# A change to a kernel

A Trainium2 kernel in raw Bass. Each change is traced through the code before it is run; then its result is given, and at the end why.

## The inputs

From the reference program:

~~~python
D_MODEL = 1024
BATCH = 1
SEQ = 512
DEPTH = 2
N_A_LAYERS = DEPTH // 2
N_B_LAYERS = DEPTH - N_A_LAYERS
D_SSM = D_MODEL
SSM_GROUP = 16
N_GROUPS = D_SSM // SSM_GROUP
STATE = 64
N_HEADS = 16
HEAD_DIM = 64
D_ATT = N_HEADS * HEAD_DIM
D_FF = 2816
CONV_W = 3
Q_BLOCK = 128
EPS = 1e-6
DT_MIN = 1e-3
DT_MAX = 1e-1
CTX_LEN = 256
GRID_W = 64
ROPE_BASE = 10000.0
GQA_HEADS = 8
GQA_KV_HEADS = 2
GQA_HEAD_DIM = 64
MLA_HEADS = 8
MLA_Q_RANK = 256
MLA_KV_RANK = 128
MLA_NOPE_DIM = 64
MLA_ROPE_DIM = 32
MLA_V_DIM = 64
ATTN_WIDTH = GQA_HEADS * GQA_HEAD_DIM + MLA_HEADS * MLA_V_DIM
ATTN_SPLITS = (GQA_HEADS * GQA_HEAD_DIM, GQA_KV_HEADS * GQA_HEAD_DIM, GQA_KV_HEADS * GQA_HEAD_DIM,
               MLA_Q_RANK, MLA_KV_RANK, MLA_ROPE_DIM, ATTN_WIDTH)
ATTN_IN = (GQA_HEADS + 2 * GQA_KV_HEADS) * GQA_HEAD_DIM + MLA_Q_RANK + MLA_KV_RANK + MLA_ROPE_DIM + ATTN_WIDTH
HY_WIDTH = D_MODEL
HY_ORDER = 2
HY_SHORT = 3
HY_BANDS = 16
HY_EMB = 1 + 2 * HY_BANDS
HY_FFN = 64
def setup_inputs(seed=0):
    out = dict(first_inputs(seed))
    for name, value in second_inputs(seed + 1).items():
        if name != "x":
            out[name + "_2"] = value
    return out
def setup_inputs(seed=0):
    import zlib
    import numpy as np
    out = dict(_drawn_inputs(seed))
    spreads = {}
    factors = {'norm_mix': 5.403,
     'norm_ffn': 2.794,
     'norm_kv': 5.363,
     'norm_final': 2.871,
     'ssm_a_re': 8.0,
     'ssm_b_re': 3.208,
     'ssm_b_im': 3.172,
     'ssm_c_re': 3.218,
     'ssm_c_im': 3.164,
     'ffn_conv_b': 8.0,
     'ctx_2': 3.129,
     'ada_b_2': 4.483,
     'norm_w_2': 4.952,
     'attn_q_norm_2': 8.0,
     'attn_k_norm_2': 8.0,
     'mla_q_norm_2': 8.0,
     'mla_kv_norm_2': 8.0,
     'hy_conv_b_2': 21.495,
     'hy_ffn_b1_2': 4.393,
     'hy_ffn_b2_2': 3.472,
     'hy_freq_2': 8.0}
    for name, (base, spread) in spreads.items():
        noise = np.random.default_rng([zlib.crc32(name.encode()), seed]).standard_normal(out[name].shape)
        drawn = base * np.exp(spread * noise) if base else spread * noise
        out[name] = __import__('jax').numpy.asarray(drawn.astype(out[name].dtype))
    for name, factor in factors.items():
        out[name] = (out[name] * factor).astype(out[name].dtype)
    return out
~~~

## The kernel

This version passes the check below. Parts that the changes do not touch are left out, as marked.

~~~python
from contextlib import ExitStack
import numpy as np
import concourse.bass as bass
from concourse import mybir
ALU = mybir.AluOpType
ACT = mybir.ActivationFunctionType
AX = mybir.AxisListType
F32 = mybir.dt.float32
P = 128
D = 1024
KT = D // P
L = 512
LC = 256
LA = LC + L
F = 2816
FT = F // P
# ... lines 17 to 23 left out
PANEL = 8 * 256
# ... lines 25 to 32 left out
COLS = {}
# ... lines 34 to 38 left out
    COLS[_name] = _n
    _n += _w
NCOLS = _n
MATS = {n: i for i, n in enumerate(("ident", "ones", "negtri", "negones", "blk", "rope", "ropem", "later"))}
def build(nc, A, out, dbg=None):
    ctx = ExitStack()
    with ctx:
# ... lines 46 to 49 left out
        X = sb("X", KT * L)[:, :].rearrange("p (k t) -> p k t", k=KT)
# ... lines 51 to 54 left out
        cols = sb("cols", NCOLS)
        sq = sb("sq", 4 * L)
        rms = sb("rms", L)
        scr = sb("scr", 4 * L)
        ada = sb("ada", 2 * 48)
        small = sb("small", 640)
        masks = ctx.enter_context(nc.sbuf_tensor("masks", [P, 2, P], mybir.dt.bfloat16))
        big = sb("big", 29760)
        psum = ctx.enter_context(nc.psum_tensor("psum", [P, 8, 512], F32))
        spec = nc.dram_tensor("spec", [2, 2, 2, P, 2048], F32, kind="Internal").ap()
        def mat(n):
            return mats[:, MATS[n] * P:(MATS[n] + 1) * P]
        def col(n, i=0, r=P):
            return cols[0:r, COLS[n] + i:COLS[n] + i + 1]
        bank_full = [sem(f"bank_full{b}") for b in range(8)]
        bank_free = [sem(f"bank_free{b}") for b in range(8)]
# ... lines 71 to 80 stand in the diff
        turn = [0]
        def take(pe, key, bank=None, n=1, release=None):
            if bank is None:
                bank = turn[0] % 8
                turn[0] += 1
            for r in {last_release[b] for b in range(bank, bank + n)} - {None}:
                pe.wait_ge(*r)
            filled[bank] += 1
            if release is None:
                freed[bank] += 1
                release = (bank_free[bank], freed[bank])
            for b in range(bank, bank + n):
                last_release[b] = release
            assert key not in tile, key
            tile[key] = (bank, filled[bank], release)
            return psum[:, bank:bank + n, :] if n > 1 else psum[:, bank, :]
        def ps(key, n=1):
            b = tile[key][0]
            return psum[:, b:b + n, :] if n > 1 else psum[:, b, :]
        def full(key):
            return bank_full[tile[key][0]], tile[key][1]
        def free(key):
            return tile[key][2]
        def fills(ins, key):
            ins.then_inc(bank_full[tile[key][0]], 1)
        def frees(ins, key):
            ins.then_inc(bank_free[tile[key][0]], 1)
        loads, occupant, loaded = [], [None] * SLOTS, [0] * SLOTS
        def panel(pe, src, kts, width=256):
            s = len(loads) % SLOTS
            loads.append([src, s, kts * width, occupant[s]])
            occupant[s] = None
            loaded[s] += 16
            pe.wait_ge(slot_full[s], loaded[s])
            return s, ring[:, s * PANEL:s * PANEL + kts * width].rearrange("p (k n) -> p k n", k=kts)
        def panel_done(s, after):
            occupant[s] = after
# ... lines 118 to 120 left out
        def bigv(at, w):
            return big[:, at:at + w]
# ... lines 123 to 137 left out
        A8 = sq[:, 1728:1856].rearrange("p (a r g) -> p a r g", a=2, r=2)
        CC = scr[:, 0:1024].rearrange("p (r g h) -> p r g h", r=2, g=GH)
        CT = scr[:, 1024:2048].rearrange("p (r g h) -> p r g h", r=2, g=GH)
        BRAW = bigv(P2, 1024).rearrange("p (r g h) -> p r g h", r=2, g=GH)
        BTMP = bigv(P2 + 1024, 1024).rearrange("p (r g h) -> p r g h", r=2, g=GH)
# ... lines 143 to 148 stand in the diff
        Q = bigv(12288, 4096).rearrange("p (k t) -> p k t", k=KT)
        O = bigv(16384, 4096).rearrange("p (k t) -> p k t", k=KT)
        ZW = 1280
# ... lines 152 to 171 left out
        Z0 = bigv(0, 4096).rearrange("p (k t) -> p k t", k=KT)
        Z1 = bigv(4096, 4096).rearrange("p (k t) -> p k t", k=KT)
        Z2 = bigv(8192, 4096).rearrange("p (k t) -> p k t", k=KT)
        ZT = Hb[:, :].rearrange("p (s n) -> p s n", s=4)
        YW = bigv(12288, 4096).rearrange("p (f a n) -> p f a n", f=2, a=4)
        DFT = bigv(16384, 4096)
        FWDC = DFT[:, 0:1024].rearrange("p (s k) -> p s k", s=4)
        FWDS = DFT[:, 1024:2048].rearrange("p (s k) -> p s k", s=4)
        INVC = DFT[:, 2048:3072].rearrange("p (f t) -> p f t", f=2)
        INVS = DFT[:, 3072:4096].rearrange("p (f t) -> p f t", f=2)
        SPEC = [bigv(20480 + 2048 * i, 2048) for i in range(2)]
        CS = bigv(24576, 2048).rearrange("p (a n) -> p a n", a=2)
        PD = bigv(26624, 2048)
        PO = scr[:, 0:2048]
        OCS = sq[:, 0:1024].rearrange("p (a n) -> p a n", a=2)
# ... lines 187 to 192 stand in the diff
        HID = sq[:, 0:1024].rearrange("p (a t) -> p a t", a=2)
        EMB = sq[:, 1024:1536]
        ARG = sq[:, 1536:2048]
        INVN = small[:, 600:616]
# ... lines 197 to 214 left out
        def _(pe):
# ... lines 216 to 230 left out
            def lin(name, w, nb, src, kts=KT, wait=None, n=L, ms=2, x_base=None):
                for p_ in range(nb):
                    s, wp = panel(pe, w[p_][:, :], kts)
# ... lines 234 to 247 left out
            for nb in range(4):
                s, wp = panel(pe, A["ssm_w_in"][nb][:, :], KT)
# ... lines 250 to 284 left out
            for t in range(8):
# ... lines 286 to 292 left out
                for r in range(2):
                    for g_ in range(4):
                        for gh in range(2):
                            c0 = (r * 4 + g_) * 64
# ... lines 297 to 300 left out
            for t in range(16):
                key = ("K", t)
                o = take(pe, key)
                if t == 0:
                    pe.wait_ge(S["ca_ready"], 1)
                for g_ in range(4):
                    g = 4 * t + g_
                    h0, gi = 64 * (g // GH), g % GH
                    for r, ca in enumerate((CAR, CAI)):
                        i = pe.matmul(o[0:16, g_ * P:(g_ + 1) * P], BB[h0:h0 + 64, r, gi, :],
# ... lines 311 to 330 stand in the diff
                o = take(pe, key)
                if t == 0:
                    pe.wait_ge(S["x_states"], 1)
# ... lines 334 to 357 left out
            lin("glu", A["ssm_w_glu"], 8, lambda k: YT[:, k, :], wait=yt_wait)
            def ffn(l):
                norm(f"ffn{l}")
                lin(f"up{l}", A[f"ffn_w_up{l}"], FT, lambda k: H[:, k, :], wait=h_wait)
                nh[0] += 8
                for nb in range(4):
                    keys = [(f"down{l}", 2 * nb + m) for m in range(2)]
                    os_ = [take(pe, k_, release=x_release(8 + 16 * l, k_[1])) for k_ in keys]
                    for kc in range(3):
                        kn = min(8, FT - 8 * kc)
                        s, wp = panel(pe, A[f"ffn_w_down{l}"][nb][:, kc * PANEL:kc * PANEL + kn * 256], kn)
                        for m in range(2):
                            for k in range(kn):
                                kk = 8 * kc + k
                                if nb == 0 and m == 0:
                                    pe.wait_ge(*free((f"up{l}", 2 * kk + 1)))
                                i = pe.matmul(os_[m], wp[:, k, m * P:(m + 1) * P], FA[:, kk, :], start=kk == 0,
                                              stop=kk == FT - 1)
                            if kc == 2:
# ... lines 377 to 385 stand in the diff
                for tp in range(2):
                    key = ("v", nb, tp)
                    o = take(pe, key)
                    for t_ in range(2):
                        for k in range(KT):
# ... lines 391 to 397 left out
            lin("q", A["attn_w_q"], 4, lambda k: H[:, k, :], wait=h_wait)
# ... lines 399 to 461 left out
            s, wp = panel(pe, A["in_kv"][0][:, :], KT)
# ... lines 463 to 479 left out
            s, wp = panel(pe, A["in_ckv"][0][:, :], KT, width=160)
# ... lines 481 to 497 left out
            s, wp = panel(pe, A["mla_w_uq"][0][:, :], 2, width=768)
# ... lines 499 to 505 left out
            s, wp = panel(pe, A["mla_w_ukv"][0][:, :], 1, width=1024)
# ... lines 507 to 527 left out
            def sm_scores(n):
# ... lines 529 to 538 left out
                for c in range(2):
                    ks = slice(c * 384, (c + 1) * 384)
# ... lines 541 to 579 left out
            lin("wo2", A["attn_w_out"], 4, lambda k: G2[:, k, :], wait=o2_wait, x_base=32)
            pe.wait_ge(S["hid_in"], 48)
# ... lines 582 to 584 left out
            pe.wait_ge(S["hid_ready"], 1)
            fills(pe.matmul(o[0:64, :], small[0:64, 64:128], HID[0:64, 0, :], start=True, stop=True), ("hid", 1))
            pe.wait_ge(S["hid_ready"], 2)
            pe.wait_ge(S["hid_one"], 1)
            pe.wait_ge(S["dft_in"], 16)
            for o_ in range(2):
                for hf in range(2):
                    u = 2 * o_ + hf
                    for d in range(2):
                        for t in range(4):
                            key = ("f", u, d, t)
                            o = take(pe, key)
                            c0 = (2 * o_ + d) * 1024 + hf * 512
                            fills(pe.matmul(o, HID[0:65, 1, t * P:(t + 1) * P], W3[0:65, c0:c0 + 512], start=True,
# ... lines 599 to 611 stand in the diff
                        for a, (tab, par) in enumerate(((FWDC, 0), (FWDC, 1), (FWDS, 0), (FWDS, 1))):
                            key = ("fs", u, f, a)
                            o = take(pe, key)
                            for t in range(2):
                                i = pe.matmul(o, tab[:, 2 * par + t, f * P:(f + 1) * P], FE[:, a // 2, 2 * par + t, :],
                                              start=t == 0, stop=t == 1)
                            fills(i, key)
            norm("nw1")
            for w in ("z0", "z1", "z2", "zg"):
# ... lines 621 to 664 stand in the diff
            norm("final2")
        @block.sync
        def _(sp):
            def put(dst, src, s):
                sp.dma_start(dst, src).then_inc(S[s], 16)
# ... lines 670 to 675 left out
            for src, s, w, after in loads:
                if after is not None:
                    sp.wait_ge(*after)
                sp.dma_start(ring[:, s * PANEL:s * PANEL + w], src).then_inc(slot_full[s], 16)
            sp.wait_ge(S["out_done"], 8)
            put(out[:, :, :], X[:, :, :], "phase")
            sp.wait_ge(S["phase"], 16)
        @block.scalar
        def _(act):
            steps = [0]
            def step(i):
                i.then_inc(S["act_step"], 1)
                steps[0] += 1
            def own():
                act.wait_ge(S["act_step"], steps[0])
# ... lines 691 to 706 left out
            def evac(key, dst, src=None, func=ACT.Copy, **kw):
                act.wait_ge(*full(key))
                frees(act.activation(dst, ps(key) if src is None else src, func, **kw), key)
# ... lines 710 to 758 left out
            def ffn(l):
                norm(f"ffn{l}", ready=x_wait)
                n_x[0] += 8
                def silu(m):
                    act.wait_ge(*free((f"up{l}", 2 * m)))
                    if m >= 2:
                        act.wait_ge(*free((f"up{l}", 2 * (m - 2) + 1)))
                    act.activation(SILU[:, m % 2, :], CONVG[:, m % 2, :], ACT.Silu).then_inc(S["silu_ready"], 1)
                for m in range(FT):
                    if m >= 2:
                        act.wait_ge(S["silu_ready"], FT * l + m - 1)
                    act.wait_ge(*full((f"up{l}", 2 * m)))
                    act.activation(CONVG[:, m % 2, :], ps((f"up{l}", 2 * m)), ACT.Identity,
                                   bias=col(f"conv{l}", 3 * FT + m), scale=col(f"conv{l}", 2 * FT + m)) \
                        .then_inc(S["conv_base"], 1)
                    if m >= 1:
                        silu(m - 1)
                silu(FT - 1)
# ... lines 777 to 852 left out
            def sm_evac(n):
                h, qt = n // 4, n % 4
                if qt == 0 and h >= 1:
                    act.wait_ge(*(full(("o2", (h - 1) // 2)) if h % 2 == 0 else (S["pt_used"], (h - 1) // 2 + 1)))
# ... lines 857 to 863 left out
            for i in range(2):
                act.wait_ge(S["arg_ready"], 2 + i)
                act.activation(HID[0:64, i, :], ARG[0:64, :], ACT.Sin).then_inc(S["hid_ready"], 1)
            for u in range(4):
# ... lines 868 to 878 stand in the diff
            for w in range(3):
                for t in range(8):
                    act.wait_ge(*full((f"z{w}", t)))
                    act.activation((Z0, Z1, Z2)[w][:, t, :], ps((f"z{w}", t)), ACT.Identity,
                                   bias=col("hyb", 8 * w + t), scale=col("hyw", 24 + 8 * w + t)) \
                        .then_inc(S["conv_base"], 1)
            for t in range(8):
# ... lines 886 to 913 stand in the diff
            steps = [0]
            def step(i):
                i.then_inc(S["pool_step"], 1)
                steps[0] += 1
            def own():
                pool.wait_ge(S["pool_step"], steps[0])
            pool.wait_ge(S["ssm_in"], 48)
            pool.wait_ge(S["pw_ready"], 1)
# ... lines 922 to 936 left out
            pool.dma_start(scr[0:16, 0:64], A["ssm_d"][:, :]).then_inc(S["d_in"], 16)
            pool.sem_inc(S["ca_ready"], 1)
            pool.wait_ge(*full(("bt", 15)))
            pool.memset(bigv(P1, 8192), 0.0).then_inc(S["t_zero"], 1)
            pool.wait_ge(S["d_in"], 16)
            dg = CT[0:16, :, :, :].rearrange("p r g h -> p (r g) h")
            pool.tensor_tensor(dg, mat("ident")[0:16, 0:16].rearrange("p (a h) -> p a h", a=1).broadcast_to([16, G, GS]),
                               scr[0:16, 0:64].rearrange("p (g a) -> p g a", a=1).broadcast_to([16, G, GS]), ALU.mult) \
                .then_inc(S["k_diag"], 1)
            for t in range(16):
# ... lines 947 to 952 stand in the diff
            pool.wait_ge(S["x_ready"], 32)
            for m in range(8):
                pool.wait_ge(*full(("down1", m)))
            pool.dma_start(XC[:, :, :], A["ctx"][:, :, :]).then_inc(S["ctx_in"], 16)
            pool.dma_start(ROPE[:, :, :], A["rope"][:, :, :]).then_inc(S["rope_in"], 16)
# ... lines 958 to 968 left out
            pool.dma_start(small[0:64, 0:128], A["hy_w12"][:, :]).then_inc(S["hid_in"], 16)
            pool.dma_start(EMB[0:33, :], A["emb"][:, :]).then_inc(S["hid_in"], 16)
            pool.dma_start(W3[0:65, :], A["hy_w3"][:, :]).then_inc(S["hid_in"], 16)
            pool.dma_start(DFT[:, :], A["dft"][:, :]).then_inc(S["dft_in"], 16)
# ... lines 973 to 978 stand in the diff
                    pool.dma_start(spec[u // 2, u % 2, f], SPO[:, :]).then_inc(S["spec_out"], 16)
            pool.wait_ge(S["spec_out"], 128)
            pool.wait_ge(S["z_ready"], 8)
            for u in range(8):
                if u == 0:
                    pool.dma_start(SPEC[0], spec[0, 0, 0]).then_inc(S["spec_in0"], 16)
                if u < 7:
                    v = u + 1
                    if v >= 2:
                        pool.wait_ge(S["yw_dve"], v - 1)
                        pool.wait_ge(S["yw_pool"], v - 1)
                    pool.dma_start(SPEC[v % 2], spec[v // 4, (v // 2) % 2, v % 2]).then_inc(S[f"spec_in{v % 2}"], 16)
                C, Sn, Kr, Qi = CS[:, 0, :], CS[:, 1, :], SPEC[u % 2][:, 0:1024], SPEC[u % 2][:, 1024:2048]
                pool.wait_ge(S[f"spec_in{u % 2}"], 16 * (u // 2 + 1))
                pool.wait_ge(S["cs_ready"], 2 * (u + 1))
                pool.wait_ge(*free(("sp", u, 0)))
                pool.wait_ge(*free(("sp", u, 2)))
# ... lines 996 to 1008 left out
        def _(dve):
            steps = [0]
            def step(i):
                i.then_inc(S["dve_step"], 1)
                steps[0] += 1
            def own():
                dve.wait_ge(S["dve_step"], steps[0])
            TT, TS, STT = dve.tensor_tensor, dve.tensor_scalar, dve.scalar_tensor_tensor
# ... lines 1017 to 1042 left out
            dve.tensor_copy(masks[:, 0, :], mat("ident")).then_inc(S["masks_ready"], 1)
# ... lines 1044 to 1104 left out
            dve.sem_inc(S["pw_ready"], 1)
# ... lines 1106 to 1144 left out
            dve.sem_inc(S["ba_ready"], 1)
# ... lines 1146 to 1149 left out
            for c in range(1, NC_ - 1):
# ... lines 1151 to 1153 left out
                own()
                step(TT(RTMP[:, 0, :, :], RTMP[:, 0, :, :], RTMP[:, 1, :, :], ALU.add))
                own()
# ... lines 1157 to 1176 stand in the diff
            for m in range(8):
                a_, b_ = ("glu", 2 * m), ("glu", 2 * m + 1)
                dve.wait_ge(*full(a_))
# ... lines 1180 to 1183 left out
                TT(X[:, m, :], X[:, m, :], t, ALU.add).then_inc(S["x_ready"], 1)
            def add_x(name, gatecol=None):
                for m in range(8):
                    key = (name, m)
                    dve.wait_ge(*full(key))
# ... lines 1189 to 1195 stand in the diff
                    key = (f"up{l}", 2 * m + 1)
                    dve.wait_ge(*full(key))
                    frees(TT(FA[:, m, :], ps(key), SILU[:, m % 2, :], ALU.mult), key)
                for m in range(FT):
                    key = (f"up{l}", 2 * m)
                    g, z = CONVG[:, m % 2, :], ps(key)
                    dve.wait_ge(S["conv_base"], FT * l + m + 1)
                    dve.wait_ge(*full(key))
                    step(STT(g[:, 1:L], z[:, 0:L - 1], col(f"conv{l}", FT + m), g[:, 1:L], ALU.mult, ALU.add))
                    own()
# ... lines 1206 to 1215 stand in the diff
                    dve.wait_ge(*full(key))
                    frees(dve.tensor_copy(VT[:, 2 * tp:2 * tp + 2, nb * 256:nb * 256 + 256],
                                          ps(key).rearrange("p (s n) -> p s n", s=2)), key)
            norm("mix1", lambda k: col("mix1", k), lambda k: H[:, k, :])
            for h in range(HEADS + 2):
                if h < HEADS:
# ... lines 1222 to 1225 left out
                    STT(SP[h % 2], z, 0.0, LN_[h % 2], ALU.max, ALU.add).then_inc(S["sp_raw"], 1)
# ... lines 1227 to 1327 left out
            for u in range(4):
                hf = u % 2
                if u:
                    for q in range(4):
                        dve.wait_ge(*full(("fs", u - 1, 1, q)))
                    dve.wait_ge(S["absr"], 8 * u)
# ... lines 1334 to 1345 left out
                for t in range(4):
                    TT(FE[:, 0, t, :], FR[:, 0, t, 0:512], FR[:, 1, t, 0:512], ALU.add).then_inc(S["evod"], 1)
                    TT(FE[:, 1, t, :], FR[:, 0, t, 0:512], FR[:, 1, t, 0:512], ALU.subtract).then_inc(S["evod"], 1)
# ... lines 1349 to 1358 stand in the diff
                    n = 2 * u + f
                    if n:
                        dve.wait_ge(S["spec_out"], 16 * n)
                    ev = [scr[:, 0:512], scr[:, 512:1024]]
                    ks = [("fs", u, f, a) for a in range(4)]
                    for a in (1, 3):
                        dve.wait_ge(*full(ks[a]))
                        frees(dve.tensor_copy(ev[a // 2], ps(ks[a])), ks[a])
                    dve.wait_ge(*free(ks[1]))
                    dve.wait_ge(*free(ks[3]))
                    dve.wait_ge(*full(ks[0]))
                    dve.wait_ge(*full(ks[2]))
# ... lines 1371 to 1375 left out
                    dve.wait_ge(*free(ks[0]))
                    dve.wait_ge(*free(ks[2]))
                    dve.sem_inc(S["spec_used"], 1)
            norm("nw1", lambda k: adac(1, 1, k), lambda k: H[:, k, :], shift=lambda k: adac(1, 0, k))
            for w in range(3):
                for t in range(8):
                    key = (f"z{w}", t)
                    g, z = (Z0, Z1, Z2)[w][:, t, :], ps(key)
                    dve.wait_ge(S["conv_base"], 2 * FT + 8 * w + t + 1)
# ... lines 1385 to 1388 left out
                    frees(i, key)
            for t in range(8):
                dve.wait_ge(*free(("zg", t)))
                dve.wait_ge(*free(("z2", t)))
                TT(Z2[:, t, :], Z2[:, t, :], scr[:, (t % 2) * L:(t % 2 + 1) * L], ALU.mult).then_inc(S["gate2"], 1)
# ... lines 1394 to 1444 stand in the diff
    r, c = w.shape
    return w.reshape(r // P, P, c // width, width).transpose(2, 1, 0, 3).reshape(c // width, P, r // P * width)
# ... lines 1447 to 1577 left out
~~~

## The check

Each version is built for the chip and then run in the instruction-level simulator with its race detector on. The run must end, and the outputs must be finite and agree with the reference within bounds. A version can fail by a data race, a semaphore race, a deadlock, NaN or inf, wrong values, a read of memory that it has not written, or a refusal by the build. The simulator fills memory that was never written with NaN and refuses most reads of bytes that still belong to an earlier tile. The race detector takes semaphore waits and drains, with what follows from them, as order. Queue order serves between TensorE's matmuls and transposes, except in the row-tile case below; on another engine it does not order a compute instruction's write after an earlier compute instruction's read, whatever the distance. It also counts as data races, when nothing orders them, two engines on one PSUM bank and 32-partition quadrant, reads included; two matmuls from different row tiles of one tiling mode into one bank and quadrant; and two Pool instructions in which different Q7 cores both read or both write the same 16 partitions, the cores being counted from each operand's start partition. A wait on an engine's compute instruction covers its earlier compute instructions. Most reads of SBUF or PSUM bytes last written under another tensor's name are refused, padding included.

## Change 1, to the kernel above

~~~diff
--- before.py
+++ after.py
@@ -71,10 +71,10 @@
         slot_full = [sem(f"slot_full{s}") for s in range(SLOTS)]
         S = {n: sem(n) for n in (
             "consts_in", "x_in", "ssm_in", "sq_ready", "sq_used", "h_ready", "x_ready", "dve_step", "act_step",
-            "pool_step", "ssm_par_act", "ba_ready", "pw_ready", "hid_one", "d_in", "masks_ready", "ca_ready", "bt_ready", "x_states", "k_diag", "t_zero", "t_in",
+            "pool_step", "ssm_par_act", "ba_ready", "pw_ready", "hid_one", "d_in", "ada_in0", "ada_in1", "ada_in2", "ada_step", "ada_sums", "masks_ready", "ca_ready", "bt_ready", "x_states", "k_diag", "t_zero", "t_in",
             "panel_read", "conv_base", "silu_ready", "kz_zero", "ln_ready", "sp_raw", "sp_ready", "cum_done",
             "w_ready", "pv_done", "s_lat", "ada_ready", "rope_in", "roped", "rot_used", "km_ready", "neg_max",
-            "p_raw", "p_ready", "pt_used", "hid_in", "hid_ready", "dec_in", "absr", "abs_used", "evod", "inv_ready", "spec_out",
+            "p_raw", "p_ready", "pt_used", "hid_in", "hid_ready", "dec_in", "absr", "abs_used", "abs_sum", "evod", "inv_ready", "spec_out",
             "spec_in0", "spec_in1", "spec_used", "os_ready", "yw_dve", "yw_pool", "cs_ready", "zs_ready", "z_ready", "gate2",
             "out_done", "ctx_in", "dft_in", "phase", "kpe_ready", "qkv_ready", "arg_ready", "dbg")}
         freed, filled, last_release, tile = [0] * 8, [0] * 8, [None] * 8, {}
@@ -143,6 +143,8 @@
         SM = small[:, :].rearrange("p (a g) -> p a g", g=32)
         FA = bigv(0, FT * L).rearrange("p (k t) -> p k t", k=FT)
         CONVG = bigv(FT * L, 2 * L).rearrange("p (k t) -> p k t", k=2)
+        ADW = [bigv(13312 + PANEL * i, PANEL).rearrange("p (k n) -> p k n", k=KT) for i in range(3)]
+        ADS = [bigv(13312 + 3 * PANEL + 3072 * i, 3072) for i in range(3)]
         SILU = bigv(FT * L + 2 * L, 2 * L).rearrange("p (k t) -> p k t", k=2)
         KZ = bigv(0, 8192).rearrange("p (h t) -> p h t", h=HEADS)
         VT = bigv(8192, 4096).rearrange("p (s n) -> p s n", s=4)
@@ -187,6 +189,7 @@
         FR = bigv(0, 8192).rearrange("p (d s n) -> p d s n", d=2, s=4)
         FE = bigv(8192, 4096).rearrange("p (d s n) -> p d s n", d=2, s=4)
         DEC = bigv(12288, 4096).rearrange("p (s n) -> p s n", s=4)
+        FSUM = bigv(28672, 512)
         FAB = [bigv(20480 + 512 * i, 512) for i in range(2)]
         SPO = bigv(21504, 2048)
         W3 = bigv(24576, 4096)
@@ -311,20 +314,6 @@
                                       ca[h0:h0 + 64, gi, 0:8, :].rearrange("p j h -> p (j h)"),
                                       start=r == 0, stop=r == 1)
                 fills(i, key)
-            for l in range(2):
-                n = 2 - l
-                key = ("ada", l)
-                o = take(pe, key)
-                pe.wait_ge(S["s_lat"], 1)
-                for p_ in range(12):
-                    s, wp = panel(pe, A[f"ada_w{l}"][p_][:, :], KT)
-                    for m in range(2):
-                        for k in range(KT):
-                            c0 = (2 * p_ + m) * 2
-                            i = pe.matmul(o[:, c0:c0 + n], wp[:, k, m * P:(m + 1) * P],
-                                          small[:, 616 + 2 * k:616 + 2 * k + n], start=k == 0, stop=k == KT - 1)
-                    i.then_inc(*((S["panel_read"], 1) if p_ < 11 else (bank_full[tile[key][0]], 1)))
-                    panel_done(s, (S["panel_read"], 11 * l + p_ + 1) if p_ < 11 else full(key))
             pe.wait_ge(S["t_in"], 128)
             for t in range(8):
                 key = ("Y", t)
@@ -377,9 +366,18 @@
                                 fills(i, keys[m])
                         if kc < 2:
                             i.then_inc(S["panel_read"], 1)
-                        panel_done(s, (S["panel_read"], 22 + 8 * l + 2 * nb + kc + 1) if kc < 2 else full(keys[1]))
+                        panel_done(s, (S["panel_read"], 8 * l + 2 * nb + kc + 1) if kc < 2 else full(keys[1]))
             ffn(0)
             norm("kv")
+            pe.wait_ge(S["ada_sums"], 36)
+            for i_ in range(3):
+                for t in range(6):
+                    key = ("ada", i_, t)
+                    o = take(pe, key)
+                    for q in range(4):
+                        i = pe.transpose(o[:, q * P:(q + 1) * P], ADS[i_][:, (4 * t + q) * P:(4 * t + q + 1) * P],
+                                         mat("ident"))
+                    fills(i, key)
             lin("k", A["kv_k"], 4, lambda k: H[:, k, :], wait=h_wait)
             for nb in range(4):
                 s, wp = panel(pe, A["kv_v"][nb][:, :], KT)
@@ -599,13 +597,10 @@
                                             stop=True), key)
                     key = ("nrm", u)
                     o = take(pe, key)
-                    for q in range(8):
-                        pe.wait_ge(S["absr"], 8 * u + q + 1)
-                        for c in range(4):
-                            i = pe.matmul(o[:, 4 * q + c:4 * q + c + 1], FAB[q % 2][:, c * P:(c + 1) * P],
-                                          mat("ones")[:, 0:1], start=True, stop=True)
-                        if q < 7:
-                            i.then_inc(S["abs_used"], 1)
+                    pe.wait_ge(S["abs_sum"], u + 1)
+                    for c in range(4):
+                        i = pe.matmul(o[:, c:c + 1], FSUM[:, c * P:(c + 1) * P], mat("ones")[:, 0:1], start=True,
+                                      stop=True)
                     fills(i, key)
                     pe.wait_ge(S["evod"], 8 * (u + 1))
                     for f in range(2):
@@ -621,44 +616,55 @@
                 lin(w, A["hy_in"][4 * ("z0", "z1", "z2", "zg").index(w):], 4, lambda k: H[:, k, :],
                     wait=h_wait if w == "z0" else None)
             nh[0] += 8
-            for o_ in range(2):
-                for hf in range(2):
-                    for t in range(4):
-                        key = ("zt", o_, hf, t)
+            def z_turn(o_, hf):
+                for t in range(4):
+                    key = ("zt", o_, hf, t)
+                    o = take(pe, key)
+                    for c in range(4):
+                        k = 4 * hf + c
+                        if t == 0:
+                            pe.wait_ge(S["z_ready"], 8 * o_ + k + 1)
+                        p0 = t // 2 + 256 * (t % 2)
+                        i = pe.transpose(o[:, c * P:(c + 1) * P], Z0[:, k, p0:p0 + 255:2], mat("ident"))
+                    fills(i, key)
+            def z_spectrum(o_, hf):
+                for f in range(2):
+                    u = 4 * o_ + 2 * hf + f
+                    for a, (tab, par) in enumerate(((FWDC, 0), (FWDC, 1), (FWDS, 0), (FWDS, 1))):
+                        key = ("sp", u, a)
                         o = take(pe, key)
-                        for c in range(4):
-                            k = 4 * hf + c
-                            if t == 0:
-                                pe.wait_ge(S["z_ready"], 8 * o_ + k + 1)
-                            p0 = t // 2 + 256 * (t % 2)
-                            i = pe.transpose(o[:, c * P:(c + 1) * P], Z0[:, k, p0:p0 + 255:2], mat("ident"))
+                        for t in range(2):
+                            if f == 0 and a in (0, 1):
+                                pe.wait_ge(*free(("zt", o_, hf, 2 * par + t)))
+                            i = pe.matmul(o, tab[:, 2 * par + t, f * P:(f + 1) * P],
+                                          ZT[:, 2 * par + t, hf * 512:hf * 512 + 512], start=t == 0, stop=t == 1)
                         fills(i, key)
-                for hf in range(2):
-                    for f in range(2):
-                        u = 4 * o_ + 2 * hf + f
-                        for a, (tab, par) in enumerate(((FWDC, 0), (FWDC, 1), (FWDS, 0), (FWDS, 1))):
-                            key = ("sp", u, a)
-                            o = take(pe, key)
-                            for t in range(2):
-                                if f == 0 and a in (0, 1):
-                                    pe.wait_ge(*free(("zt", o_, hf, 2 * par + t)))
-                                i = pe.matmul(o, tab[:, 2 * par + t, f * P:(f + 1) * P],
-                                              ZT[:, 2 * par + t, hf * 512:hf * 512 + 512], start=t == 0, stop=t == 1)
-                            fills(i, key)
-                    for c in range(4):
-                        key = ("y", o_, 4 * hf + c)
-                        o = take(pe, key)
-                        if c == 0:
-                            pe.wait_ge(S["yw_dve"], 2 * (2 * o_ + hf + 1))
-                            pe.wait_ge(S["yw_pool"], 2 * (2 * o_ + hf + 1))
-                        for par in range(2):
-                            for f in range(2):
-                                for q, tab in enumerate((INVC, INVS)):
-                                    i = pe.matmul(o[:, par * 256:par * 256 + 256],
-                                                  YW[:, f, 2 * q + par, c * P:(c + 1) * P],
-                                                  tab[:, f, par * 256:par * 256 + 256], start=f == 0 and q == 0,
-                                                  stop=f == 1 and q == 1)
-                        fills(i, key)
+            def z_back(o_, hf):
+                for c in range(4):
+                    key = ("y", o_, 4 * hf + c)
+                    o = take(pe, key)
+                    if c == 0:
+                        pe.wait_ge(S["yw_dve"], 2 * (2 * o_ + hf + 1))
+                        pe.wait_ge(S["yw_pool"], 2 * (2 * o_ + hf + 1))
+                    for par in range(2):
+                        for f in range(2):
+                            for q, tab in enumerate((INVC, INVS)):
+                                i = pe.matmul(o[:, par * 256:par * 256 + 256], YW[:, f, 2 * q + par, c * P:(c + 1) * P],
+                                              tab[:, f, par * 256:par * 256 + 256], start=f == 0 and q == 0,
+                                              stop=f == 1 and q == 1)
+                    fills(i, key)
+            z_turn(0, 0)
+            z_spectrum(0, 0)
+            z_turn(0, 1)
+            z_spectrum(0, 1)
+            z_back(0, 0)
+            z_turn(1, 0)
+            z_back(0, 1)
+            z_spectrum(1, 0)
+            z_turn(1, 1)
+            z_spectrum(1, 1)
+            z_back(1, 0)
+            z_back(1, 1)
             def z_wait(k):
                 pe.wait_ge(S["z_ready"], 16 + k + 1)
             lin("wo3", A["hy_w_out"], 4, lambda k: Z0[:, k, :], wait=z_wait, x_base=40)
@@ -868,11 +874,8 @@
                 for q in range(8):
                     d, t = q // 4, q % 4
                     act.wait_ge(*free(("f", u, d, t)))
-                    if u or q >= 2:
-                        if q >= 2:
-                            act.wait_ge(S["abs_used"], 7 * u + q - 1)
-                        else:
-                            act.wait_ge(*full(("nrm", u - 1)))
+                    if 8 * u + q >= 2:
+                        act.wait_ge(S["abs_used"], 8 * u + q - 1)
                     act.activation(FAB[q % 2], FR[:, d, t, 0:512], ACT.Abs).then_inc(S["absr"], 1)
             norm("nw1", ready=x_wait)
             n_x[0] += 8
@@ -886,28 +889,40 @@
                 if t >= 2:
                     act.wait_ge(S["gate2"], t - 1)
                 evac(("zg", t), scr[:, (t % 2) * L:(t % 2 + 1) * L], func=ACT.Silu)
-            for o_ in range(2):
-                for hf in range(2):
-                    for t in range(4):
-                        if o_ == 0 and hf == 0 and t == 0:
-                            act.wait_ge(*full(("zg", 7)))
-                        evac(("zt", o_, hf, t), ZT[:, t, hf * 512:hf * 512 + 512])
-                for hf in range(2):
-                    for f in range(2):
-                        u = 4 * o_ + 2 * hf + f
-                        if u:
-                            act.wait_ge(S["cs_ready"], 2 * u)
-                            act.wait_ge(*free(("sp", u - 1, 0)))
-                            act.wait_ge(*free(("sp", u - 1, 2)))
-                        for a, i in ((1, 0), (3, 1)):
-                            evac(("sp", u, a), OCS[:, i, :])
-                    for c in range(4):
-                        k = 4 * hf + c
-                        if 8 * o_ + k >= 2:
-                            act.wait_ge(*free(("y", (8 * o_ + k - 2) // 8, (8 * o_ + k - 2) % 8)))
-                        act.wait_ge(S["z_ready"], 8 * o_ + k + 1)
-                        act.activation(rms[:, 0:L] if k % 2 else sq[:, 1024:1536], Z0[:, k, :], ACT.Copy,
-                                       scale=col("skip", 8 * o_ + k)).then_inc(S["zs_ready"], 1)
+            def z_turn(o_, hf):
+                for t in range(4):
+                    if o_ == 0 and hf == 0 and t == 0:
+                        act.wait_ge(*full(("zg", 7)))
+                    evac(("zt", o_, hf, t), ZT[:, t, hf * 512:hf * 512 + 512])
+            def z_odd(o_, hf):
+                for f in range(2):
+                    u = 4 * o_ + 2 * hf + f
+                    if u:
+                        act.wait_ge(S["cs_ready"], 2 * u)
+                        act.wait_ge(*free(("sp", u - 1, 0)))
+                        act.wait_ge(*free(("sp", u - 1, 2)))
+                    for a, i in ((1, 0), (3, 1)):
+                        evac(("sp", u, a), OCS[:, i, :])
+            def z_skip(o_, hf):
+                for c in range(4):
+                    k = 4 * hf + c
+                    if 8 * o_ + k >= 2:
+                        act.wait_ge(*free(("y", (8 * o_ + k - 2) // 8, (8 * o_ + k - 2) % 8)))
+                    act.wait_ge(S["z_ready"], 8 * o_ + k + 1)
+                    act.activation(rms[:, 0:L] if k % 2 else sq[:, 1024:1536], Z0[:, k, :], ACT.Copy,
+                                   scale=col("skip", 8 * o_ + k)).then_inc(S["zs_ready"], 1)
+            z_turn(0, 0)
+            z_odd(0, 0)
+            z_turn(0, 1)
+            z_odd(0, 1)
+            z_skip(0, 0)
+            z_turn(1, 0)
+            z_skip(0, 1)
+            z_odd(1, 0)
+            z_turn(1, 1)
+            z_odd(1, 1)
+            z_skip(1, 0)
+            z_skip(1, 1)
             norm("final2", ready=x_wait)
         @block.gpsimd
         def _(pool):
@@ -947,6 +962,14 @@
                 pool.wait_ge(*free(("K", t)))
             pool.wait_ge(S["k_diag"], 1)
             pool.tensor_tensor(KA[0:16, :, 0:16], KA[0:16, :, 0:16], dg, ALU.add).then_inc(S["k_diag"], 1)
+            for m in range(16):
+                pool.wait_ge(*full(("glu", m)))
+            for n in range(24):
+                if n >= 3:
+                    q = n - 3
+                    pool.wait_ge(S["ada_sums"], 2 * q + 2 if q < 12 else 24 + q - 12 + 1)
+                pool.dma_start(bigv(13312 + PANEL * (n % 3), PANEL), A[f"ada_w{n // 12}"][n % 12][:, :]) \
+                    .then_inc(S[f"ada_in{n % 3}"], 16)
             for m in range(8):
                 pool.wait_ge(*full(("down0", m)))
             pool.memset(bigv(0, 8192), 0.0).then_inc(S["kz_zero"], 1)
@@ -973,6 +996,18 @@
             pool.dma_start(DEC[:, :, :], A["decay"][:, :, :]).then_inc(S["dec_in"], 16)
             pool.memset(HID[64:65, 1, :], 1.0).then_inc(S["hid_one"], 1)
             for u in range(4):
+                for q in range(8):
+                    pool.wait_ge(S["absr"], 8 * u + q + 1)
+                    if q == 0:
+                        if u:
+                            pool.wait_ge(*full(("nrm", u - 1)))
+                        i = pool.tensor_copy(FSUM, FAB[0])
+                    else:
+                        pool.wait_ge(S["abs_used"], 8 * u + q)
+                        i = pool.tensor_tensor(FSUM, FSUM, FAB[q % 2], ALU.add)
+                    i.then_inc(S["abs_used"], 1)
+                pool.wait_ge(S["abs_used"], 8 * u + 8)
+                pool.sem_inc(S["abs_sum"], 1)
                 for f in range(2):
                     n = 2 * u + f
                     pool.wait_ge(S["spec_used"], n + 1)
@@ -1157,20 +1192,6 @@
                 step(TT(XST[:, c + 1, :, :], XST[:, c + 1, :, :], RTMP[:, 0, :, :], ALU.add))
             own()
             dve.sem_inc(S["x_states"], 1)
-            for l in range(2):
-                n = 2 - l
-                dve.wait_ge(*full(("ada", l)))
-                av = ada[:, 48 * l:48 * l + 48].rearrange("p (m c) -> p m c", c=2)
-                pv = ps(("ada", l))[:, 0:48].rearrange("p (m c) -> p m c", c=2)
-                bv = cols[:, COLS[f"adab{l}"]:COLS[f"adab{l}"] + 24].rearrange("p (m a) -> p m a", a=1) \
-                    .broadcast_to([P, 24, n])
-                frees(TT(av[:, :, 0:n], pv[:, :, 0:n], bv, ALU.add), ("ada", l))
-                dve.wait_ge(*free(("ada", l)))
-                nv = cols[:, COLS[f"nw{l}"]:COLS[f"nw{l}"] + 8].rearrange("p (m a) -> p m a", a=1).broadcast_to([P, 8, n])
-                step(TS(av[:, 8:16, 0:n], av[:, 8:16, 0:n], 1.0, None, ALU.add))
-                own()
-                step(TT(av[:, 8:16, 0:n], av[:, 8:16, 0:n], nv, ALU.mult))
-                own()
             def adac(l, part, k, c=0):
                 o = 48 * l + (8 * part + k) * 2 + c
                 return ada[:, o:o + 1]
@@ -1189,7 +1210,51 @@
                     i = TT(X[:, m, :], ps(key), X[:, m, :], ALU.add) if gatecol is None else \
                         STT(X[:, m, :], ps(key), gatecol(m), X[:, m, :], ALU.mult, ALU.add)
                     i.then_inc(S["x_ready"], 1)
-            def ffn(l):
+            ADA = [(0, 0), (0, 1), (1, 0)]
+            used = [0]
+            def ada_panel(n):
+                l, p_ = n // 12, n % 12
+                if n == 0:
+                    dve.wait_ge(S["s_lat"], 1)
+                dve.wait_ge(S[f"ada_in{n % 3}"], 16 * (n // 3 + 1))
+                for k in range(KT):
+                    for v in range(2 - l):
+                        acc = ADS[2 * l + v][:, p_ * 256:p_ * 256 + 256]
+                        sv = small[:, 616 + 2 * k + v:617 + 2 * k + v]
+                        if k:
+                            dve.wait_ge(S["ada_step"], used[0] - (1 if l == 0 and (k < KT - 1 or v == 0) else 0))
+                            i = STT(acc, ADW[n % 3][:, k, :], sv, acc, ALU.mult, ALU.add)
+                        else:
+                            i = TS(acc, ADW[n % 3][:, k, :], sv, None, ALU.mult)
+                        if k < KT - 1:
+                            i.then_inc(S["ada_step"], 1)
+                            used[0] += 1
+                        else:
+                            i.then_inc(S["ada_sums"], 1)
+            def ada_finish():
+                for i_, (l, v) in enumerate(ADA):
+                    for t in range(6):
+                        key = ("ada", i_, t)
+                        dve.wait_ge(*full(key))
+                        av = ada[:, 48 * l:48 * l + 48].rearrange("p (m c) -> p c m", c=2)[:, v, 4 * t:4 * t + 4]
+                        frees(dve.tensor_reduce(av, ps(key).rearrange("p (q n) -> p q n", q=4), AX.X, ALU.add), key)
+                for i_, (l, v) in enumerate(ADA):
+                    for t in range(6):
+                        dve.wait_ge(*free(("ada", i_, t)))
+                for l in range(2):
+                    n = 2 - l
+                    av = ada[:, 48 * l:48 * l + 48].rearrange("p (m c) -> p m c", c=2)
+                    bv = cols[:, COLS[f"adab{l}"]:COLS[f"adab{l}"] + 24].rearrange("p (m a) -> p m a", a=1) \
+                        .broadcast_to([P, 24, n])
+                    nv = cols[:, COLS[f"nw{l}"]:COLS[f"nw{l}"] + 8].rearrange("p (m a) -> p m a", a=1) \
+                        .broadcast_to([P, 8, n])
+                    step(TT(av[:, :, 0:n], av[:, :, 0:n], bv, ALU.add))
+                    own()
+                    step(TS(av[:, 8:16, 0:n], av[:, 8:16, 0:n], 1.0, None, ALU.add))
+                    own()
+                    step(TT(av[:, 8:16, 0:n], av[:, 8:16, 0:n], nv, ALU.mult))
+                    own()
+            def ffn(l, beside=None):
                 norm(f"ffn{l}", lambda k: col(f"ffn{l}", k), lambda k: H[:, k, :])
                 def gate(m):
                     dve.wait_ge(S["silu_ready"], FT * l + m + 1)
@@ -1206,10 +1271,16 @@
                     frees(STT(g[:, 2:L], z[:, 0:L - 2], col(f"conv{l}", m), g[:, 2:L], ALU.mult, ALU.add), key)
                     if m >= 1:
                         gate(m - 1)
+                    if beside is not None:
+                        beside(m)
                 gate(FT - 1)
+                if beside is not None:
+                    for n in range(FT, 24):
+                        beside(n)
                 add_x(f"down{l}")
-            ffn(0)
+            ffn(0, ada_panel)
             norm("kv", lambda k: col("kv", k), lambda k: H[:, k, :])
+            ada_finish()
             for nb in range(4):
                 for tp in range(2):
                     key = ("v", nb, tp)
@@ -1349,10 +1420,7 @@
                 key = ("nrm", u)
                 dve.wait_ge(*full(key))
                 sm = small[:, 596:600]
-                step(dve.tensor_reduce(sm, ps(key)[:, 0:32].rearrange("p (q c) -> p c q", c=4), AX.X, ALU.add))
-                own()
-                i = TS(sm, sm, float(L), None, ALU.mult)
-                frees(i, key)
+                frees(TS(sm, ps(key)[:, 0:4], float(L), None, ALU.mult), key)
                 dve.wait_ge(*free(key))
                 step(dve.reciprocal(INVN[:, 8 * (u // 2) + 4 * hf:8 * (u // 2) + 4 * hf + 4], sm))
                 for f in range(2):
@@ -1394,51 +1462,59 @@
             for t in range(8):
                 dve.wait_ge(*free(("z0", t)))
                 dve.sem_inc(S["z_ready"], 1)
-            for o_ in range(2):
+            def z_product(o_, hf):
+                for f in range(2):
+                    u = 4 * o_ + 2 * hf + f
+                    ks = [("sp", u, a) for a in range(4)]
+                    if u:
+                        dve.wait_ge(S["yw_pool"], u)
+                        dve.wait_ge(S["yw_dve"], u)
+                    for a in range(4):
+                        dve.wait_ge(*full(ks[a]))
+                    dve.wait_ge(*free(ks[1]))
+                    dve.wait_ge(*free(ks[3]))
+                    oc, os_ = OCS[:, 0, :], OCS[:, 1, :]
+                    cs_ = S["cs_ready"]
+                    TT(CS[:, 0, 0:512], ps(ks[0]), oc, ALU.add).then_inc(cs_, 1)
+                    frees(TT(CS[:, 0, 512:1024], ps(ks[0]), oc, ALU.subtract), ks[0])
+                    TT(CS[:, 1, 0:512], ps(ks[2]), os_, ALU.add).then_inc(cs_, 1)
+                    frees(TT(CS[:, 1, 512:1024], os_, ps(ks[2]), ALU.subtract), ks[2])
+                    dve.wait_ge(*free(ks[0]))
+                    dve.wait_ge(*free(ks[2]))
+                    dve.wait_ge(cs_, 2 * (u + 1))
+                    dve.wait_ge(S[f"spec_in{u % 2}"], 16 * (u // 2 + 1))
+                    C, Sn, Kr, Qi = CS[:, 0, :], CS[:, 1, :], SPEC[u % 2][:, 0:1024], SPEC[u % 2][:, 1024:2048]
+                    step(TT(PD[:, 0:1024], C, Kr, ALU.mult))
+                    step(TT(PD[:, 1024:2048], Sn, Qi, ALU.mult))
+                    own()
+                    step(TT(PD[:, 0:1024], PD[:, 0:1024], PD[:, 1024:2048], ALU.subtract))
+                    own()
+                    if u >= 2 and u % 2 == 0:
+                        dve.wait_ge(*full(("y", (u - 2) // 4, 4 * (((u - 2) // 2) % 2) + 3)))
+                    step(TT(YW[:, f, 0, :], PD[:, 0:512], PD[:, 512:1024], ALU.add))
+                    own()
+                    TT(YW[:, f, 1, :], PD[:, 0:512], PD[:, 512:1024], ALU.subtract).then_inc(S["yw_dve"], 1)
+            def z_back(o_, hf):
                 part = (Z1, Z2)[o_]
-                for hf in range(2):
-                    for f in range(2):
-                        u = 4 * o_ + 2 * hf + f
-                        ks = [("sp", u, a) for a in range(4)]
-                        if u:
-                            dve.wait_ge(S["yw_pool"], u)
-                            dve.wait_ge(S["yw_dve"], u)
-                        for a in range(4):
-                            dve.wait_ge(*full(ks[a]))
-                        dve.wait_ge(*free(ks[1]))
-                        dve.wait_ge(*free(ks[3]))
-                        oc, os_ = OCS[:, 0, :], OCS[:, 1, :]
-                        cs_ = S["cs_ready"]
-                        TT(CS[:, 0, 0:512], ps(ks[0]), oc, ALU.add).then_inc(cs_, 1)
-                        frees(TT(CS[:, 0, 512:1024], ps(ks[0]), oc, ALU.subtract), ks[0])
-                        TT(CS[:, 1, 0:512], ps(ks[2]), os_, ALU.add).then_inc(cs_, 1)
-                        frees(TT(CS[:, 1, 512:1024], os_, ps(ks[2]), ALU.subtract), ks[2])
-                        dve.wait_ge(*free(ks[0]))
-                        dve.wait_ge(*free(ks[2]))
-                        dve.wait_ge(cs_, 2 * (u + 1))
-                        dve.wait_ge(S[f"spec_in{u % 2}"], 16 * (u // 2 + 1))
-                        C, Sn, Kr, Qi = CS[:, 0, :], CS[:, 1, :], SPEC[u % 2][:, 0:1024], SPEC[u % 2][:, 1024:2048]
-                        step(TT(PD[:, 0:1024], C, Kr, ALU.mult))
-                        step(TT(PD[:, 1024:2048], Sn, Qi, ALU.mult))
-                        own()
-                        step(TT(PD[:, 0:1024], PD[:, 0:1024], PD[:, 1024:2048], ALU.subtract))
-                        own()
-                        if u >= 2 and u % 2 == 0:
-                            dve.wait_ge(*full(("y", (u - 2) // 4, 4 * (((u - 2) // 2) % 2) + 3)))
-                        step(TT(YW[:, f, 0, :], PD[:, 0:512], PD[:, 512:1024], ALU.add))
-                        own()
-                        TT(YW[:, f, 1, :], PD[:, 0:512], PD[:, 512:1024], ALU.subtract).then_inc(S["yw_dve"], 1)
-                    for c in range(4):
-                        k = 4 * hf + c
-                        key = ("y", o_, k)
-                        dve.wait_ge(*full(key))
-                        dve.wait_ge(S["zs_ready"], 8 * o_ + k + 1)
-                        zs = rms[:, 0:L] if k % 2 else sq[:, 1024:1536]
-                        frees(STT(Z0[:, k, :].rearrange("p (t a) -> p a t", a=2),
-                                  ps(key).rearrange("p (a t) -> p a t", a=2), INVN[:, 8 * o_ + k:8 * o_ + k + 1],
-                                  zs.rearrange("p (t a) -> p a t", a=2), ALU.mult, ALU.add), key)
-                        dve.wait_ge(*free(key))
-                        TT(Z0[:, k, :], Z0[:, k, :], part[:, k, :], ALU.mult).then_inc(S["z_ready"], 1)
+                for c in range(4):
+                    k = 4 * hf + c
+                    key = ("y", o_, k)
+                    dve.wait_ge(*full(key))
+                    dve.wait_ge(S["zs_ready"], 8 * o_ + k + 1)
+                    zs = rms[:, 0:L] if k % 2 else sq[:, 1024:1536]
+                    frees(STT(Z0[:, k, :].rearrange("p (t a) -> p a t", a=2),
+                              ps(key).rearrange("p (a t) -> p a t", a=2), INVN[:, 8 * o_ + k:8 * o_ + k + 1],
+                              zs.rearrange("p (t a) -> p a t", a=2), ALU.mult, ALU.add), key)
+                    dve.wait_ge(*free(key))
+                    TT(Z0[:, k, :], Z0[:, k, :], part[:, k, :], ALU.mult).then_inc(S["z_ready"], 1)
+            z_product(0, 0)
+            z_product(0, 1)
+            z_back(0, 0)
+            z_back(0, 1)
+            z_product(1, 0)
+            z_product(1, 1)
+            z_back(1, 0)
+            z_back(1, 1)
             add_x("wo3", lambda m: adac(1, 2, m))
             norm("final2", lambda k: col("final2", k), lambda k: X[:, k, :], sig="out_done")
 def _panels(w, width=256):
~~~

### Trace

**Step 1. Hunks in order.**
- Semaphores: `ada_in0..2`, `ada_step`, `ada_sums` and `abs_sum` are added.
- Views of `big`: `ADW` (13312 to 19456), `ADS` (19456 to 28672) and `FSUM` (28672 to 29184).
- PE: the two `("ada", l)` groups, their 24 ring panels and the `s_lat` wait go. The `panel_read` base drops by 22. 18 transposes `("ada", i_, t)` come after `norm("kv")`.
- PE `nrm`: four one-column matmuls on `FSUM` instead of 32 on `FAB`.
- PE, ACT and DVE: the z loops become functions called in a new order.
- ACT: `FAB` reuse now waits on `abs_used` counted 8 per u.
- Pool: 24 weight DMAs before the `down0` waits; a summing loop into `FSUM`.
- DVE: old ada block removed; `ada_panel` runs beside `ffn(0)`, `ada_finish` after `norm("kv")`; the `nrm` reduce is removed.

**Step 2. Space and legality.** `FA` ends at 22·512 = 11264, `CONVG` at 12288, `SILU` at 13312, where `ADW` begins. `ADS` ends at 19456 + 9216 = 28672 and `FSUM` at 29184, below 29760. A panel is 8·256 = 2048 wide, so its DMA destination matches. STT takes `ADW`, a [P,1] scalar and `acc`, all from partition 0. Pool touches only SBUF. Six new semaphores sit within the 256 on the core, of which some are reserved.

**Step 3. Ring and `panel_read`.** Ada gave 22 increments, all removed. Down gives two for each nb: l=0, nb=0, kc=0 waits 1; nb=3, kc=1 waits 8; l=1 starts at 9. The counts agree.

**Step 4. Does Pool's first DMA overwrite live SSM data?** Pool waits `full(("glu", m))` for all 16, so PE has finished with `YT` and, by its order, with the Y operands. `x_states` puts the DVE state work before those matmuls. DVE's own glu temporaries (lines 1180-1183) are left out, so their place cannot be checked. No printed line puts them in 13312 to 19456. DVE's first `ADS` write follows `ada_in0`, hence the same glu waits.

**Step 5. `ADW` slots.** n=0,1,2 need no slot wait. n=3 waits `ada_sums` 2, which is both last sums of panel 0. n=14 (q=11) waits 24; n=15 (q=12) waits 25; n=23 (q=20) waits 33. Each is the last read of that slot's panel. `ada_in{n%3}` has one DMA in flight, since n+3 is issued only after DVE has consumed n; panel 23 waits 16·8=128, its eighth load. Intermediate DMA counts cannot satisfy a wait.

**Step 6. `acc` read after write.** l=0: k=0 makes two increments. k=1, v=0 waits 1, the v=0 product; v=1 has `used`=3 and waits 2, the v=1 product. At k=7, `used`=14: v=0 waits 13 (k=6, v=0) and v=1 waits 14 (k=6, v=1), because the k=7 results increment `ada_sums`. With l=1 each trip waits for the full count. Sums are 24 + 12 = 36, PE's wait.

**Step 7. Is the arithmetic the same?** `ADS[2*l+v]` holds the per-partition sum over k. Transposing block 4t+q and reducing X gives that block's 128 outputs, one per partition, written to `[:, v, 4t:4t+4]`. The old rhs columns `616+2k+v` are the same scalars, for v=0,1 at l=0 and v=0 at l=1. Bias, plus one and weight follow with `own()` between them. `s_lat` is now waited for by DVE at n=0.

**Step 8. Can DVE and Pool block each other?** Pool's DMAs need only glu and DVE progress; DVE panel m needs DMA m. FT is 22, so n=22 and 23 run after `gate(21)`, before `add_x`. Pool takes up `down0` only after DMA 23, which needs sum 33, reached at panel 20. PE waits for 36 only after the kv norm. The 18 takes need frees from `ada_finish`, which needs nothing from `lin("k")`. No cycle appears.

**Step 9. Who overwrites `ADS` or `ADW` next?** K evacuations need `full(k)`, behind the transposes on PE. Pool's `KZ` memset covers 0 to 8192 only. `Q` and `O` follow mix1, which DVE starts after `ada_finish`, where it waited for all transposes. Bank rotation goes from 2 takes to 18, equal modulo 8, so later banks do not shift.

**Step 10. `FAB` and `FSUM`.** ACT at j=8u+q waits `abs_used` j-1, so use j-2 has finished: j=2 waits 1, j=8 waits 7, j=31 waits 30. Pool waits `absr` j+1, and for its running sum `abs_used` 8u+q. At q=0, u≥1, `full(("nrm", u-1))` clears PE's read. `abs_sum` is raised after the wait for 8u+8, so PE reads a finished sum. Earlier users of 28672 and above precede, through `absr`, the engines' earlier work. For `SPEC[0]`'s later DMA over `FAB`, Pool has already waited for its own reads.

**Step 11. Does `sm` lose an order?** TS writes `small[:, 596:600]` after the former reciprocal read it. The chain is reciprocal, later DVE frees of `f`, ACT `absr`, Pool, `abs_sum`, PE `nrm`, then DVE's `full(key)`. The wait `free(key)` covers the new reciprocal's read.

**Step 12. Banks in the new z order.** Groups of four: zt00, sp0, sp1, zt01, sp2, sp3, y00, zt10, y01, sp4, sp5, zt11, sp6, sp7, y10, y11. Each group reuses the banks of the one two before it. y00 needs sp2 freed: DVE frees sp(2,0) and sp(2,2) before its `full(("y", 0, 3))` wait, and ACT frees the odd ones. zt10 needs sp3, freed in `z_product(0, 1)` and `z_odd(0, 1)`. y01 needs y00, freed in DVE's `z_back(0, 0)`. zt11 needs sp4, sp6 needs sp5, y10 needs sp6; all come earlier in the DVE and ACT orders.

**Step 13. Is there a cycle around y(0,3)?** DVE at u=2 stalls until PE fills y(0,3). PE first runs sp3, needing zt01 freed by ACT, which already happened. y00 wants `yw_dve` and `yw_pool` of 2, from u=0,1. ACT at u=3 waits `cs_ready` 6, incremented before DVE's stall. At u=6 the target is y(1,3), with the same pattern. Pool's `YW` waits (996-1008) are left out and not altered.

**Step 14. `Z0`, `ZT` and skip buffers.** `z_turn(1, 0)` waits `z_ready` 9 to 12, which `z_back(0, 0)` gives; it needs `zs_ready` 1 to 4 from `z_skip(0, 0)`, ahead of ACT's `z_turn(1, 0)`. ZT half 0 is rewritten after `full(zt10)`, behind sp0 and sp1 on PE. `z_turn(1, 1)` waits up to 16, given by `z_back(0, 1)` before DVE's u=4. Skip j waits for y j-2 freed, still in y order. `z_back` writes `Z0` after a y that PE issued behind the matching zt reads.

**Step 15. Weighing.** No printed line leads to a fault. The riskiest access is Pool's `ADW` DMA over former SSM space, closed by `pool.wait_ge(*full(("glu", m)))`, except for unseen DVE temporaries. Next is the `YW` reuse, closed by the y(0,3) wait. The forecast is a pass.

Verdict before the run: it passes the check (chance of passing: 80 in 100).

### Result

The version passed the check.

## Why change 1 passed

A near version failed with a data race:

~~~text
RaceCondition: Single-core race (core 0)
READ(big) without proper synchronization with prior op WRITE(big) which is DVE instruction #436, but this READ is only synchronized with DVE instructions through #435.
[cut]
~~~

From that version to this one:

~~~diff
--- before.py
+++ after.py
@@ -1223,5 +1223,5 @@
                         sv = small[:, 616 + 2 * k + v:617 + 2 * k + v]
                         if k:
-                            dve.wait_ge(S["ada_step"], used[0] - (1 - l))
+                            dve.wait_ge(S["ada_step"], used[0] - (1 if l == 0 and (k < KT - 1 or v == 0) else 0))
                             i = STT(acc, ADW[n % 3][:, k, :], sv, acc, ALU.mult, ALU.add)
                         else:
~~~

The likeliest place to break was the running sum in `ada_panel`, where each `STT` reads the `acc` that the same engine wrote one k earlier. For l == 0 two sums alternate, so between a write and its reader one other product increments `ada_step`, and waiting for `used[0] - 1` is enough.

At k = 7 that breaks off: the product increments `ada_sums`, not `ada_step`. In panel 0 `used[0]` is 14 before both k = 7 products. v = 0 needs the k = 6, v = 0 write, count 13. v = 1 needs the k = 6, v = 1 write, count 14.

The new expression subtracts 1 for v = 0 and 0 for v = 1, giving 13 and 14. The near version's `(1 - l)` gave 13 for both, so the v = 1 read was ordered one write too early. That fits the message: the write is DVE #436, the read is covered through #435. Likely #436 is a k = 6, v = 1 write; the message does not name the read.

The rule is the checker's, as the message and the one repaired DVE wait together show: on DVE, same-engine order does not cover a read after a write. The Trainium skill's page on VectorE says that the drain does not make it safe either, though one intervening op removed the measured staleness; here the v = 0 product intervenes. Chip behaviour of the near version: not run.

The trace in hindsight. The forecast was right. Step 6 decided it: it ran k = 7 by hand, found `used` = 14, and gave v = 0 the wait 13 and v = 1 the wait 14, because the last products increment `ada_sums`. That is exactly the point on which the near version fails. Step 15 nevertheless named other accesses as the riskiest.

Step 1 miscounts: `("ada", i_, t)` names 18 PSUM tiles, each filled by four transposes, so 72 transposes and not 18.

Step 4 rested on left-out glu temporaries, step 11 on left-out evacuations of `f`, and step 13 on left-out Pool waits. The pass settles these doubts for the simulator only.

To carry over. Where a running sum's wait counts the engine's own increments with a fixed lag, recount the lag at the last trip if that trip increments another semaphore, and do it for each of the interleaved sums.
